# A change to a kernel

A Trainium2 kernel in raw Bass. Each change is traced through the code before it is run; then its result is given, and at the end why.

## The inputs

From the reference program:

~~~python
D_MODEL = 2048
BATCH = 1
SEQ = 512
DEPTH = 1
DEC_BATCH = 8
DEC_SEQ = 1
PAST_LEN = 2048
PAGE_SIZE = 128
D_ATT = D_MODEL // 2
D_LRU = D_MODEL - D_ATT
HEAD_DIM = 128
N_ATT_HEADS = D_ATT // HEAD_DIM
N_LRU_BLOCKS = 8
LRU_BLOCK = D_LRU // N_LRU_BLOCKS
CONV_W = 4
LRU_C = 8.0
D_FF = 4 * D_MODEL
Q_BLOCK = 128
D_IN_COLS = 3 * D_ATT + N_ATT_HEADS + 2 * D_LRU
EPS = 1e-6
NEG_INF = -1e30
kernel_name = 'hymba_rglru_fox_decode_step'
~~~

The reference program's inputs, by name, type and shape:

~~~text
x_prompt: float32 [1, 512, 2048]
x_sample: float32 [8, 1, 2048]
cache_k: float32 [1, 160, 128, 8, 128]
cache_v: float32 [1, 160, 128, 8, 128]
cache_logf: float32 [1, 160, 128, 8]
state_conv: float32 [1, 8, 3, 1024]
state_h: float32 [1, 8, 1024]
page_table: int32 [8, 16]
g_mix: float32 [1, 2048]
w_in: float32 [1, 2048, 5128]
b_f: float32 [1, 8]
w_conv: float32 [1, 4, 1024]
b_conv: float32 [1, 1024]
w_gate_a: float32 [1, 8, 128, 128]
b_gate_a: float32 [1, 1024]
w_gate_x: float32 [1, 8, 128, 128]
b_gate_x: float32 [1, 1024]
lru_lambda: float32 [1, 1024]
g_att_out: float32 [1, 1024]
g_lru_out: float32 [1, 1024]
w_out: float32 [1, 2048, 2048]
g_ffn: float32 [1, 2048]
w_up: float32 [1, 2048, 8192]
w_down: float32 [1, 8192, 2048]
g_final: float32 [2048]
~~~

## The kernel

This version passes the check below. Parts that the changes do not touch are left out, as marked.

~~~python
from contextlib import ExitStack
import concourse.bass as bass
from concourse import mybir
F32 = mybir.dt.float32
F32R = mybir.dt.float32r
I32 = mybir.dt.int32
U32 = mybir.dt.uint32
ALU = mybir.AluOpType
ACT = mybir.ActivationFunctionType
AX = mybir.AxisListType
RED = bass.bass_isa.ReduceOp
P = 128
EPS = 1e-6
NEG = -1e30
LRU_C = 8.0
def hymba_step(nc, x_prompt, x_sample, cache_k, cache_v, cache_logf, state_conv, state_h, page_table,
               g_mix, w_in, b_f, w_conv, b_conv, w_gate_a, b_gate_a, w_gate_x, b_gate_x, lru_lambda,
               g_att_out, g_lru_out, w_out, g_ffn, w_up, w_down, g_final,
               y_prompt, y_sample, new_k_p, new_v_p, new_f_p, new_conv_p, new_h_p,
               new_k_s, new_v_s, new_f_s, new_conv_s, new_h_s):
    SEQ, D = x_prompt.shape[1], x_prompt.shape[2]
    NB = x_sample.shape[0]
    T = SEQ + NB
    HT = T // 2
    HB = SEQ - HT
    KD = D // P
    NH, HD = cache_k.shape[3], cache_k.shape[4]
    DA = NH * HD
    NL = (D - DA) // P
    NPG = page_table.shape[1]
    FF = w_up.shape[2]
    CW = w_conv.shape[1]
    TT = SEQ // P
    SCALE = float(HD) ** -0.5
    CH = 8
    NC = FF // P // CH
    NKS, NVS = 4, 4
    NHH = NH // 2
    LAG = 6
    assert HD == P and NH == NL == NB == CH == 8 and KD == 16 and T % 4 == 0 and NPG % 4 == 0 and TT == 4
    w_in_v = w_in[0].rearrange("(k p) c -> p k c", p=P)
    w_out_v = w_out[0].rearrange("(k p) c -> p k c", p=P)
    w_up_v = w_up[0].rearrange("(k p) c -> p k c", p=P)
    w_down_v = w_down[0].rearrange("(g k p) c -> g p k c", p=P, k=CH)
    k_pages = cache_k[0].rearrange("g p h d -> g p (h d)")
    v_pages = cache_v[0].rearrange("g p h d -> g p (h d)")
    COL_F, COL_X, COL_G = 3 * DA, 3 * DA + NH, 3 * DA + NH + NL * P
    U_Q, U_L = 1, 1 + NH
    U_O = U_L + 4 * NH
    U_F = U_O + KD
    UC = 2 * CH
    TC = CH + 2 * CH
    N_UNITS = U_F + NC * UC
    R_CONV, R_BCONV = 0, CW * NL
    R_BA, R_BX, R_LAM = R_BCONV + NL, R_BCONV + 2 * NL, R_BCONV + 3 * NL
    R_GATT, R_GLRU = R_LAM + NL, R_LAM + 2 * NL
    R_GMIX = R_GLRU + NL
    R_GFFN, R_GFIN = R_GMIX + KD, R_GMIX + 2 * KD
    assert R_GFIN + KD == P
    xT_spill = nc.dram_tensor("xT_spill", [P, KD, T], F32, kind="Internal").ap()
    with ExitStack() as ctx:
        def sb(name, shape, dt=F32, scope=ctx):
            return scope.enter_context(nc.sbuf_tensor(name, shape, dt))
        def sem(name):
            return ctx.enter_context(nc.semaphore(name))
        PS = ctx.enter_context(nc.psum_tensor("PS", [P, 8, 512], F32))
        A = sb("A", [P, KD, T])
        RAW = sb("RAW", [P, 2, 2048])
        WH = [sb(f"WH{s}", [P, 2048], F32R) for s in range(2)]
        WL = [sb(f"WL{s}", [P, 2048], F32R) for s in range(2)]
        ident = sb("ident", [P, P])
        ones = sb("ones", [P, P])
        PRM = sb("PRM", [P, P])
        first_scope, mix_scope, ffn_scope, x_scope = ExitStack(), ExitStack(), ExitStack(), ExitStack()
        XH = sb("XH", [P, KD, T], F32R, x_scope)
        XL = sb("XL", [P, KD, T], F32R, x_scope)
        loop_scope = ExitStack()
        PGT = sb("PGT", [1, NB * NPG], I32, loop_scope)
        SUF = sb("SUF", [P, NH, NB, NPG], scope=loop_scope)
        maskneg = sb("maskneg", [P, P], scope=loop_scope)
        FT = sb("FT", [P, TT, NH], scope=loop_scope)
        LS = sb("LS", [P, TT + 2, NH], scope=loop_scope)
        CPOS = sb("CPOS", [P, NL], scope=loop_scope)
        CNEG = sb("CNEG", [P, NL], scope=loop_scope)
        H0 = sb("H0", [P, NL, NB], scope=loop_scope)
        CST = sb("CST", [P, NL, NB * (CW - 1)], scope=loop_scope)
        XT = sb("XT", [P, TT, D], scope=first_scope)
        XS = sb("XS", [NB, D], scope=first_scope)
        PRW = sb("PRW", [P, P], scope=first_scope)
        XN0 = sb("XN0", [P, 2, T], scope=first_scope)
        RS0 = sb("RS0", [P, T], scope=first_scope)
        DG = sb("DG", [P, TT, P], scope=first_scope)
        DGS = sb("DGS", [NB, NB], scope=first_scope)
# ... lines 94 to 96 left out
        LG = sb("LG", [P, P, NH], scope=first_scope)
        LT = sb("LT", [P, NH, P], scope=first_scope)
        MT = sb("MT", [P, NH, P], scope=first_scope)
        SHW = sb("SHW", [NB, NL * P], scope=first_scope)
        SCW = sb("SCW", [NB * (CW - 1), NL * P], scope=first_scope)
        YH = sb("YH", [NH, T], scope=first_scope)
        IDX = sb("IDX", [P, 1], U32, first_scope)
        TOT = sb("TOT", [P, NH], scope=first_scope)
# ... lines 105 to 107 left out
        YF = sb("YF", [P, TT + 2, NH], scope=first_scope)
        Z0, Z1, Z2 = (sb(f"Z{n}", [P, TT + 2, NH], scope=first_scope) for n in range(3))
        BF = sb("BF", [NH, 1], scope=first_scope)
        first_scope.close()
        KR = sb("KR", [P, NKS, NH * HD], scope=mix_scope)
        VR = sb("VR", [P, NVS, NHH * HD], scope=mix_scope)
        QB = sb("QB", [P, NH * HD], scope=mix_scope)
        QCOL = sb("QCOL", [P, NH], scope=mix_scope)
        GW = sb("GW", [P, 2, P], scope=mix_scope)
        qcur = sb("qcur", [P, SEQ], scope=mix_scope)
        kT = sb("kT", [P, SEQ], scope=mix_scope)
        AV = sb("AV", [P, NHH * HD], scope=mix_scope)
        ktok = qcur[:, :].rearrange("p (j d) -> p j d", j=TT)
        vtok = sb("vtok", [P, TT, HD], scope=mix_scope)
        PR = sb("PR", [P, 1280], scope=mix_scope)
        vT = PR[:, 0:SEQ]
        PT = sb("PT", [P, 1280], scope=mix_scope)
        XC = sb("XC", [P, T], scope=mix_scope)
        XW = sb("XW", [P, CW - 1 + SEQ + NB * CW], scope=mix_scope)
        SC = sb("SC", [P, NH, NPG], scope=mix_scope)
        KS = sb("KS", [P, NH, NB], scope=mix_scope)
        VS = sb("VS", [P, NH, NB], scope=mix_scope)
        MX = sb("MX", [P, NH, NB], scope=mix_scope)
        M8 = sb("M8", [P, NH], scope=mix_scope)
        MALL = sb("MALL", [P, NH], scope=mix_scope)
        NM = sb("NM", [P, TT], scope=mix_scope)
        NMS = sb("NMS", [P, TT], scope=mix_scope)
        SUMS = sb("SUMS", [P, TT], scope=mix_scope)
        RSUM = sb("RSUM", [P, TT], scope=mix_scope)
        HALL = sb("HALL", [P, 1 + NB, NL], scope=mix_scope)
        CVALL = sb("CVALL", [P, (1 + NB) * (CW - 1), NL], scope=mix_scope)
        mix_scope.close()
        loop_scope.close()
        kr = KR[:, :, :].rearrange("p s f -> p (s f)")
        NSQ, NXN, NRS, NMEAN = (kr[:, 0:2 * T].rearrange("p (s t) -> p s t", s=2), kr[:, 2 * T:4 * T].rearrange("p (s t) -> p s t", s=2),
                 kr[:, 4 * T:6 * T].rearrange("p (s t) -> p s t", s=2), kr[:, 6 * T:7 * T])
        DEN = kr[:, 7 * T:7 * T + NH * NB].rearrange("p (h b) -> p h b", h=NH)
        PVS = kr[:, 7 * T + NH * NB:7 * T + 2 * NH * NB].rearrange("p (h b) -> p h b", h=NH)
        KROW = VR[0:NB, 0:2, :].rearrange("p s f -> p (s f)")
        VROW = VR[0:NB, 2:4, :].rearrange("p s f -> p (s f)")
        SQ = sb("SQ", [P, 2, T], scope=ffn_scope)
        ACC = sb("ACC", [P, T], scope=ffn_scope)
        GA = sb("GA", [P, 2, T], scope=ffn_scope)
        RS = sb("RS", [P, T], scope=ffn_scope)
        RT = sb("RT", [P, 2, T], scope=ffn_scope)
        HF = sb("HF", [P, 2, T], scope=ffn_scope)
        MS = sb("MS", [P, TT + 1], scope=ffn_scope)
        RK = sb("RK", [P, TT + 1], scope=ffn_scope)
        HH = sb("HH", [P, CH, T], F32R, ffn_scope)
        HL = sb("HL", [P, CH, T], F32R, ffn_scope)
        ffn_scope.close()
        x_scope.close()
        YT = sb("YT", [P, TT, D])
        YS = sb("YS", [NB, D])
# ... lines 162 to 180 left out
        cum_ps, suf_ps, cum_ready = sem("cum_ps"), sem("suf_ps"), sem("cum_ready")
        logf_out, pgt_in = sem("logf_out"), sem("pgt_in")
        qcol_ready, qb_ps, qb_ready = sem("qcol_ready"), sem("qb_ps"), sem("qb_ready")
        k_full = [sem(f"k_full{s}") for s in range(NKS)]
        v_full = [sem(f"v_full{s}") for s in range(NVS)]
        v_used0 = sem("v_used0")
        v_acc, v_summed = sem("v_acc"), sem("v_summed")
        pool_prod, k_scored, v_used = sem("pool_prod"), sem("k_scored"), sem("v_used")
        dve_prod = sem("dve_prod")
        qdf_ready, s_done, nm_ready, exp_done = sem("qdf_ready"), sem("s_done"), sem("nm_ready"), sem("exp_done")
# ... lines 191 to 211 left out
        def at(n, half):
            return n % 2, n // 2 + half
        def out_of_banks(t):
            return [(tile_out[0], (t + 1) // 2), (tile_out[1], t // 2)]
        def one(i):
            return bass.ds(i, 1)
        def pair_view(pair):
            return PS[:, 2 * pair:2 * pair + 2, 0:HT]
        S_AT = [(4, 0), (4, 128), (5, 0), (6, 0)]
        P_AT = [0, 128, 384, 768]
        PT_BANK = [(4, 0), (5, 0), (6, 0), (6, 256)]
        PT_AT = [0, 512, 896, 1152]
        K_Q = NPG // 4
# ... lines 225 to 230 left out
        def _(sp):
            def load_unit(n, half, src, peeled=False):
                slot, w = at(n, half)
                if not peeled:
                    sp.wait_ge(lo_done, 2 * w + slot - 1)
                for part in range(2):
                    load_part(slot, src, part)
            def load_part(slot, src, part):
                raw = RAW[:, slot, :].rearrange("p (k c) -> p k c", c=src.shape[2])
                n = src.shape[1] // 2
                ks = slice(part * n, (part + 1) * n)
                sp.dma_start(raw[:, ks, :], src[:, ks, :]).then_inc(raw_full[slot], 16)
            def cols(view, c):
                return view[:, :, bass.ds(c, P)]
# ... lines 245 to 248 left out
            for j in range(TT):
                sp.dma_start(XT[:, j, :], x_prompt[0, j * P:(j + 1) * P, :]).then_inc(x_in[j], 16)
                for src, r in rows[3 * j:3 * j + 3]:
                    n = src.shape[0] * src.shape[1] // P
                    sp.dma_start(PRW[r:r + n, :], src.rearrange("a (n q) -> (a n) q", q=P)).then_inc(table_in, 16)
            load_unit(0, 0, cols(w_in_v, COL_F), True)
            sp.wait_ge(ss0_ready, 1)
            load_unit(1, 0, cols(w_in_v, 0), True)
            load_unit(2, 0, cols(w_in_v, P))
            sp.dma_start(PGT[:, :], page_table.rearrange("(a b) n -> a (b n)", a=1)).then_inc(pgt_in, 16)
            sp.wait_ge(x_ready[0], KD // 2)
            sp.wait_ge(x_ready[1], KD // 2)
# ... lines 261 to 263 left out
            sp.dma_start(SCW[:, :], state_conv[0].rearrange("b j c -> (b j) c")).then_inc(setup_in, 16)
            sp.dma_start(BF[:, :], b_f.rearrange("a h -> h a")).then_inc(bf_in, 16)
            load_unit(3, 0, cols(w_in_v, 2 * P))
            with sp.Fori(1, (NH - 2) // 2) as j:
                load_unit(2, j, cols(w_in_v, P * (2 * j + 1)))
                load_unit(3, j, cols(w_in_v, P * (2 * j + 2)))
            load_unit(U_Q + NH - 1, 0, cols(w_in_v, P * (NH - 1)))
            load_unit(U_L, 0, cols(w_in_v, DA))
            load_unit(U_L + 1, 0, cols(w_in_v, 2 * DA))
            sp.wait_ge(logf_ready, 1)
            sp.dma_start(new_f_p[0, 0].rearrange("(j p) h -> p j h", p=P), LS[:, 0:TT, :]).then_inc(logf_out, 16)
            sp.dma_start(new_f_s[0, :, 0, :], LS[0:NB, TT, :]).then_inc(logf_out, 16)
            sp.wait_ge(cum_ready, 3)
            sp.wait_ge(state_ready, 2)
            sp.wait_ge(pgt_in, 16)
            def step(i, head, prev, nxt, first_v=False):
                for q in range(4):
                    if head:
                        src = [lambda: cols(w_in_v, COL_X + P * i), lambda: cols(w_in_v, COL_G + P * i),
                               lambda: cols(w_in_v, DA + P * (i + 1)) if nxt else cols(w_out_v, 0),
                               lambda: cols(w_in_v, 2 * DA + P * (i + 1)) if nxt else cols(w_out_v, P)][q]()
                        slot, w = at(U_L + 2 + q, 2 * i)
                    if head and q == 1:
                        if prev:
                            sp.wait_ge(gates_ps, i)
                        sp.dma_start(GW[:, 0, :], w_gate_a[0, one(i), :, :].rearrange("a p c -> p (a c)")).then_inc(gw_full, 16)
                        sp.dma_start(GW[:, 1, :], w_gate_x[0, one(i), :, :].rearrange("a p c -> p (a c)")).then_inc(gw_full, 16)
                    for part in range(4):
                        if head:
                            if part == 0:
                                sp.wait_ge(lo_done, 2 * w + slot - 1)
                            if part % 2 == 0:
                                load_part(slot, src, part // 2)
                        if prev:
                            b = K_Q * q + part
                            value_half(i - 1, b, 1, first_v)
                            if b % 2:
                                value_half(i - 1, b, 0, first_v)
                            elif b >= LAG:
                                if head or b - LAG < NPG // 2:
                                    value_half(i - 1, b - LAG, 0, first_v)
                            elif not first_v:
                                value_half(i - 2, b + NPG - LAG, 0, False)
            def value_half(h, b, half, first):
                g = page(h, b)
                slot = b % 2 if half else 2 + b % 2
                if not first or b >= 2:
                    if half:
                        sp.wait_ge(v_used, NPG * h + b - 1)
                    else:
                        sp.wait_ge(v_used0 if b % 2 else v_acc, NPG // 2 * h + b // 2)
                sp.dma_start(VR[:, slot, :],
                             v_pages[one(g), :, half * NHH * HD:(half + 1) * NHH * HD].rearrange("a p f -> p (a f)"))\
                  .then_inc(v_full[slot], 16)
            def page(i, b):
                return sp.value_load(PGT[0:1, one(i * NPG + b)], min_val=0, max_val=cache_k.shape[1] - 1)
            step(0, True, False, True)
            step(1, True, True, True, True)
            with sp.Fori(2, NB - 1) as i:
                step(i, True, True, True)
            step(NB - 1, True, True, False)
            step(NB, False, True, False)
            for slot, b, used, count in last_halves:
                g = page(NB - 1, b)
                sp.wait_ge(used, count)
                sp.dma_start(VR[:, slot, :], v_pages[one(g), :, 0:NHH * HD].rearrange("a p f -> p (a f)")).then_inc(v_full[slot], 16)
            sp.wait_ge(xn_ready, KD + NL)
            sp.dma_start(A[:, NH:KD, :], xT_spill[:, NH:KD, :]).then_inc(respilled, 16)
            sp.wait_ge(tail_rows, 1)
            hr = (CW - 1) * NL
            sp.dma_start(new_h_p[0].rearrange("a (n q) -> (a n) q", q=P), QB[0:NL, 0:P]).then_inc(tail_out, 16)
            sp.dma_start(new_h_s[0].rearrange("a (n q) -> (a n) q", q=P), QB[NL:NL * (NB + 1), 0:P]).then_inc(tail_out, 16)
# ... lines 336 to 368 left out
        def _(pool):
# ... lines 370 to 378 left out
            pool.wait_ge(xs_t, 1)
            pool.affine_select(out=low[:, :], in_=ones[:, :], compare_op=ALU.is_gt, fill=0.0, base=0,
                               pattern=[[-1, P]], channel_multiplier=1).then_inc(masks_ready, 1)
            pool.affine_select(out=tri[:, :], in_=ones[:, :], compare_op=ALU.is_ge, fill=0.0, base=0,
                               pattern=[[1, P]], channel_multiplier=-1).then_inc(masks_ready, 1)
            later_v = later[:, :].rearrange("p (b n) -> p b n", b=NB)
            pool.wait_ge(masks_ready, 2)
            pool.affine_select(out=later_v, in_=low[:, :].rearrange("p (b n) -> p b n", b=NB), compare_op=ALU.is_gt,
                               fill=0.0, base=NPG, pattern=[[NPG, NB], [0, NPG]], channel_multiplier=-1)\
                .then_inc(masks_ready, 1)
            pool.dma_start(IDX[:, :], page_table.rearrange("b (n a) -> (b n) a", a=1).bitcast(U32)).then_inc(gather_in, 16)
            pool.wait_ge(gather_in, 16)
            pool.indirect_dma_start(LG[:, :, :].rearrange("p k h -> p (k h)"), None,
                                    cache_logf[0].rearrange("g k h -> g (k h)"),
                                    bass.IndirectOffsetOnAxis(ap=IDX[:, 0:1], axis=0)).then_inc(gather_in, 16)
            def load_keys(i, b):
                g = pool.value_load(PGT[0:1, one(i * NPG + b)], min_val=0, max_val=cache_k.shape[1] - 1)
                pool.dma_start(KR[:, b % NKS, :], k_pages[one(g), :, :].rearrange("a p f -> p (a f)")).then_inc(k_full[b % NKS], 16)
            def step(i, first, last):
                for m in range(NPG // 2):
                    def loads():
                        for b in (2 * m + 2, 2 * m + 3):
                            if last and b >= NPG:
                                continue
                            if not first or b >= NKS:
                                pool.wait_ge(k_scored, NPG * i + b - NKS + 1)
                            load_keys(i, b)
                    loads()
                    if m == 0:
                        pool.wait_ge(qb_ready, i + 1)
                    b = 2 * m + 1
                    pool.wait_ge(k_full[b % NKS], 16 * (NPG // NKS * i + b // NKS + 1))
                    pool.tensor_tensor(KR[:, b % NKS, :], KR[:, b % NKS, :], QB[:, :], ALU.mult).then_inc(pool_prod, 1)
                pool.wait_ge(m8_ready, i + 1)
                pool.sem_inc(m8_seen, 1)
                pool.partition_all_reduce(MALL[:, :], M8[:, :], P, RED.max).then_inc(mall_ready, 1)
            pool.wait_ge(cum_ready, 3)
            pool.wait_ge(state_ready, 2)
            pool.wait_ge(pgt_in, 16)
            load_keys(0, 0)
            load_keys(0, 1)
            step(0, True, False)
            with pool.Fori(1, NB - 1) as i:
                step(i, False, False)
            step(NB - 1, False, True)
            def accumulate(n):
                with pool.Fori(0, KD // 2) as j:
                    for s in range(2):
                        g = KD * n + 2 * j + s
                        pool.wait_ge(acc_sq, g + 1)
                        pool.wait_ge(acc_used, g + 2)
                        pool.tensor_tensor(ACC[:, :], ACC[:, :], SQ[:, s, :], ALU.add).then_inc(acc_used, 1)
            pool.wait_ge(xl_ready, 2 * KD)
            pool.wait_ge(tail_out, 7 * 16)
            pool.wait_ge(k_out, 16 * NH)
            pool.wait_ge(v_out, 16 * NH)
            pool.wait_ge(logf_out, 2 * 16)
            pool.memset(ACC[:, :], 0.0).then_inc(acc_used, 2)
            accumulate(0)
            pool.wait_ge(ss_done, 3)
# ... lines 439 to 442 left out
        def _(act):
            def split_hi(n, half, tiles=None, peeled=False):
                slot, w = at(n, half)
                act.wait_ge(raw_full[slot], 32 * (w + 1))
                if not peeled:
                    act.wait_ge(tile_done, 2 * w + slot - 1 if tiles is None else tiles)
                nc.scalar.activation(WH[slot][:, :], RAW[:, slot, :], ACT.Copy).then_inc(hi_done, 1)
            def tile_wait(n, half):
                slot, w = at(n, half)
                act.wait_ge(tile_done, 2 * w + slot + 1)
                return slot
            def squares(base, k0, k1, SQ):
                for k in range(k0, k1):
                    if base + k >= 2:
                        act.wait_ge(sq_used, base + k - 1)
                    nc.scalar.activation(SQ[:, k % 2, :], A[:, k, :], ACT.Square).then_inc(sq_ready, 1)
            def root(g, dst, banks, tiles):
                act.wait_ge(ss_done, g)
                nc.scalar.activation(dst.rearrange("p (a t) -> p a t", a=2), PS[:, banks:banks + 2, 0:HT],
                                     ACT.Sqrt, scale=1.0 / (P * tiles), bias=EPS).then_inc(root_ready, 1)
            def hi_parts(base, k0, k1, XN):
                with act.Fori(k0 // 2, k1 // 2) as j:
                    for s in range(2):
                        act.wait_ge(xn_ready, base + 2 * j + s + 1)
                        nc.scalar.activation(XH[:, one(2 * j + s), :], XN[:, s, :], ACT.Copy).then_inc(xh_ready, 1)
# ... lines 468 to 481 left out
            def x_out(k):
                act.wait_ge(x_t, k + 1)
                nc.scalar.activation(A[:, k, 0:SEQ], PS[:, 4, :], ACT.Copy).then_inc(x_ready[0], 1)
# ... lines 485 to 494 left out
            for k in range(KD):
                if k % 2 == 0 and k + 8 < KD:
                    x_out(k + 8)
                if k == 4:
# ... lines 499 to 501 left out
            def query_out(n, half, k):
                slot = tile_wait(n, half)
                nc.scalar.activation(A[:, one(k), :].rearrange("p a (c t) -> p (a c) t", c=2),
                                     pair_view(slot), ACT.Copy).then_inc(tile_out[slot], 1)
# ... lines 506 to 545 left out
            def softmax(h):
                act.wait_ge(nm_ready, h + 1)
                for t in range(TT):
                    bank, c = S_AT[t]
                    n = (t + 1) * P
                    ins = nc.scalar.activation(PR[:, P_AT[t]:P_AT[t] + n], PS[:, bank, c:c + n], ACT.Exp,
                                               scale=SCALE, bias=NMS[:, t:t + 1], accum_out=SUMS[:, t:t + 1])
                ins.then_inc(exp_done, 1)
            def transposed(h):
                for n, (c0, c1, bank) in enumerate(((0, 512, 4), (512, 896, 5), (896, 1280, 6))):
                    act.wait_ge(pt_ps, 3 * h + n + 1)
                    nc.scalar.activation(PT[:, c0:c1], PS[:, bank, 0:c1 - c0], ACT.Copy).then_inc(pt_ready, 1)
            def attended(h):
                act.wait_ge(att_ps, h + 1)
                nc.scalar.activation(A[:, one(h), 0:SEQ].rearrange("p a t -> p (a t)"), PS[:, 4, :], ACT.Copy)\
                    .then_inc(att_ready, 1)
            def rows_out(full, dst, samples, i):
                nc.scalar.activation(dst[:, 0:HT], PS[:, 2 * full, 0:HT], ACT.Copy)
                nc.scalar.activation(dst[:, HT:SEQ], PS[:, 2 * full + 1, 0:HB], ACT.Copy)
                nc.scalar.activation(samples[:, one(i), :].rearrange("p a b -> p (a b)"), PS[:, 2 * full + 1, HB:HT], ACT.Copy)\
                    .then_inc(tile_out[full], 1)
            def step(i, head, prev):
                def broadcast_query():
                    if head:
                        act.wait_ge(qb_ps, i + 1)
                        if prev:
                            act.wait_ge(k_scored, NPG * i)
                        nc.scalar.activation(QB[:, :].rearrange("p (a n) -> p a n", a=2), PS[:, 4:6, :], ACT.Copy,
                                             scale=SCALE).then_inc(qb_ready, 1)
                def next_hi():
                    if head:
                        split_hi(U_L + 1, 2 * i)
                if prev:
                    gates(i - 1, next_hi, broadcast_query)
                else:
                    next_hi()
                    broadcast_query()
                if head:
                    slot = tile_wait(U_L, 2 * i)
                    split_hi(U_L + 2, 2 * i)
                    if prev:
                        act.wait_ge(s_done, i)
                    rows_out(slot, kT, KS, i)
                if prev:
                    softmax(i - 1)
                if prev:
                    transposed(i - 1)
                if head:
                    rows_out(tile_wait(U_L + 1, 2 * i), vT, VS, i)
                    split_hi(U_L + 3, 2 * i)
                if prev:
                    attended(i - 1)
                if head:
                    slot = tile_wait(U_L + 2, 2 * i)
                    if prev:
                        act.wait_ge(lru_done, i)
                    W3 = CW - 1
                    nc.scalar.activation(XW[:, W3:W3 + HT], PS[:, 2 * slot, 0:HT], ACT.Copy)
                    nc.scalar.activation(XW[:, W3 + HT:W3 + SEQ], PS[:, 2 * slot + 1, 0:HB], ACT.Copy)
                    nc.scalar.activation(XW[:, W3 + SEQ:].rearrange("p (b j) -> p b j", j=CW)[:, :, W3],
                                         PS[:, 2 * slot + 1, HB:HT], ACT.Copy).then_inc(tile_out[slot], 1)
                    split_hi(U_L + 4, 2 * i)
                    for tr, tok, ready, stored, bank, dst in ((ktr_ps, ktok, ktok_ready, k_out, 5, new_k_p),
                                                              (vtr_ps, vtok[:, :, :], vtok_ready, v_out, 6, new_v_p)):
                        act.wait_ge(tr, i + 1)
                        if prev:
                            act.wait_ge(stored, 16 * i)
                        nc.scalar.activation(tok, PS[:, bank, :].rearrange("p (j d) -> p j d", j=TT), ACT.Copy)\
                            .then_inc(ready, 1)
                        act.wait_ge(ready, i + 1)
                        act.dma_start(dst[0, 0, :, one(i), :].rearrange("(j p) a d -> p j (a d)", p=P), tok)\
                            .then_inc(stored, 16)
                    act.wait_ge(shifted, i + 1)
                    nc.scalar.activation(SUF[:, :, one(i), :].rearrange("p h a n -> p h (a n)"), SC[:, :, :], ACT.Exp)\
                        .then_inc(pp_ready, 1)
                    slot = tile_wait(U_L + 3, 2 * i)
                    nc.scalar.activation(PT[:, T:2 * T].rearrange("p (a t) -> p a t", a=2), pair_view(slot),
                                         ACT.Gelu_apprx_tanh).then_inc(tile_out[slot], 1)
            step(0, True, False)
            with act.Fori(1, NH) as i:
                step(i, True, True)
            step(NH, False, True)
            act.wait_ge(k_scored, NPG * NB)
            act.wait_ge(lru_done, NL)
            squares(-NH, NH, KD, NSQ)
# ... lines 631 to 647 left out
            def square_out(n, k, s, tile, tile_half):
                slot, w = at(tile, tile_half)
                act.wait_ge(tile_out[slot], w + 1)
                act.wait_ge(acc_used, KD * n + k + 1)
                nc.scalar.activation(SQ[:, s, :], A[:, one(k), :].rearrange("p a t -> p (a t)"), ACT.Square).then_inc(acc_sq, 1)
# ... lines 653 to 664 left out
            def up(c, j, first=False):
                for s in range(2):
                    split_hi(U_F + 1 + s, c * (UC // 2) + j, TC * c + 2 * j + (U_F + s))
                    if first and s == 0:
                        root(3, RS[:, :], 4, KD)
                    slot, w = at(U_F + s, c * (TC // 2) + j)
                    act.wait_ge(tile_out[slot], w + 1)
                    act.wait_ge(hl_ready, CH * c + 2 * j + s + 1)
                    nc.scalar.activation(HF[:, s, :], RT[:, s, :], ACT.Square)
                    act.drain()
                    nc.scalar.activation(HH[:, one(2 * j + s), :].rearrange("p a t -> p (a t)"), HF[:, s, :], ACT.Copy)\
                        .then_inc(h_ready, 1)
            def chunk(c, first=False):
                if first:
                    up(c, 0, True)
                with act.Fori(1 if first else 0, CH // 2) as j:
                    up(c, j)
                with act.Fori(0, CH // 2) as j:
                    for s in range(2):
                        split_hi(U_F + CH + 1 + s, c * (UC // 2) + j, TC * c + 4 * j + (U_F + CH + 2 * s))
# ... lines 685 to 689 left out
            def y_rows(k):
                act.wait_ge(y_t, k + 3)
                nc.scalar.activation(YT[:, :, k * P:(k + 1) * P], PS[:, 4, :].rearrange("p (j f) -> p j f", j=TT), ACT.Copy)\
                    .then_inc(yt_ready[0], 1)
            def ys_rows(k):
                bank = 6 + k % 4 // 2
                act.wait_ge(y_t, k + 4)
                nc.scalar.activation(YS[:, k * P:(k + 2) * P], PS[0:NB, bank, 0:2 * P], ACT.Copy).then_inc(ys_ready[bank - 6], 1)
            for k in range(KD):
                if k % 2 == 0 and k < KD - 2:
                    n = k // 2
                    split_hi(U_F + CH + 1 + n, (NC - 1) * (UC // 2), TC * (NC - 1) + U_F + CH + 2 * n)
# ... lines 702 to 707 left out
                if k % 4 == 3:
                    ys_rows(k - 3)
                if k % 4 == 1 and k > 1:
                    ys_rows(k - 3)
            act.wait_ge(tok_ms, 1)
# ... lines 713 to 723 left out
        def _(dve):
            V = nc.vector
            def split_lo(n, half):
                slot, w = at(n, half)
                dve.wait_ge(hi_done, 2 * w + slot + 1)
                V.tensor_tensor(WL[slot][:, :], RAW[:, slot, :], WH[slot][:, :].bitcast(F32), ALU.subtract)\
                    .then_inc(lo_done, 1)
            def tile_wait(n, half):
                slot, w = at(n, half)
                dve.wait_ge(tile_done, 2 * w + slot + 1)
                return slot
            def inverse(y, m):
                V.reciprocal(y, y)
                dve.drain()
                V.tensor_tensor(m, m, y, ALU.mult)
                dve.drain()
                V.scalar_tensor_tensor(m, m, -0.5, y, ALU.mult, ALU.mult)
                dve.drain()
                return V.scalar_tensor_tensor(y, m, 1.5, y, ALU.add, ALU.mult)
            def inverse_root(g, y, m, banks, tiles):
                dve.wait_ge(root_ready, g)
                V.tensor_scalar(m.rearrange("p (a t) -> p a t", a=2), PS[:, banks:banks + 2, 0:HT], 1.0 / (P * tiles), EPS,
                                ALU.mult, ALU.add).then_inc(ms_read, 1)
                return inverse(y, m)
            def add_tile(k, tile, tile_half):
                slot = tile_wait(tile, tile_half)
                a = A[:, one(k), :].rearrange("p a (c t) -> p (a c) t", c=2)
                V.tensor_tensor(a, pair_view(slot), a, ALU.add).then_inc(tile_out[slot], 1)
# ... lines 752 to 766 left out
            def x_out(k):
                dve.wait_ge(x_t, k + 1)
                V.tensor_copy(A[:, k, 0:SEQ], PS[:, 5, :]).then_inc(x_ready[1], 1)
# ... lines 770 to 848 left out
            def score(i, pages):
                for b in pages:
                    if b % 2:
                        dve.wait_ge(pool_prod, NPG // 2 * i + b // 2 + 1)
                    else:
                        dve.wait_ge(k_full[b % NKS], 16 * (NPG // NKS * i + b // NKS + 1))
                        V.tensor_tensor(KR[:, b % NKS, :], KR[:, b % NKS, :], QB[:, :], ALU.mult).then_inc(dve_prod, 1)
                        dve.wait_ge(dve_prod, NPG // 2 * i + b // 2 + 1)
                    V.tensor_reduce(SC[:, :, b], KR[:, b % NKS, :].rearrange("p (h d) -> p h d", h=NH), AX.X, ALU.add)\
                        .then_inc(k_scored, 1)
            def add_values(h, pages, first=False):
                for b in pages:
                    if b == 0:
                        dve.wait_ge(pp_ready, h + 1)
                        if not first:
                            dve.wait_ge(v_summed, h)
                    else:
# ... lines 866 to 875 left out
            def recurrence(h, meanwhile):
                R, I, TH, U = PR[:, 0:T], PR[:, T:2 * T], PT[:, 0:T], XW[:, CW - 1:CW - 1 + T]
# ... lines 878 to 896 left out
            def conv(i):
# ... lines 898 to 911 left out
                V.tensor_copy(CVALL[:, CW - 1:, one(i)].rearrange("p (b j) a -> p b (j a)", b=NB), tails[:, :, 1:CW])\
                    .then_inc(conv_done, 1)
            def step(i, head, prev, older=True):
                h = i - 1
                def add(pages):
                    if prev:
                        add_values(h, pages, not older)
                def add_older(pages):
                    if prev and older:
                        add_values(h - 1, pages)
                if head:
                    if not prev:
                        split_lo(U_L + 1, 0)
                        for s, v in out_of_banks(U_L):
# ... lines 926 to 928 left out
                add_older([10])
                if prev:
                    recurrence(h, lambda: split_lo(U_L + 1, 2 * i) if head else None)
                    V.tensor_tensor(PT[:, 0:SEQ].rearrange("p (j k) -> p j k", j=TT), ident[:, :].unsqueeze(1).to_broadcast([P, TT, P]),
                                    FT[:, :, one(h)].to_broadcast([P, TT, P]), ALU.mult)
                    dve.wait_ge(k_out, 16 * i)
                    V.tensor_copy(qcur[:, :], A[:, one(h), 0:SEQ].rearrange("p a t -> p (a t)")).then_inc(qdf_ready, 1)
                add_older([12])
                if head:
                    dve.wait_ge(qb_ready, i + 1)
                    score(i, range(0, 2))
                add_older([14])
                if head:
                    score(i, range(2, 4))
                    split_lo(U_L + 2, 2 * i)
                if prev:
                    dve.wait_ge(s_done, h + 1)
                    for t in range(TT):
# ... lines 947 to 949 left out
                    V.tensor_scalar(NMS[:, :], NM[:, :], SCALE, None, ALU.mult).then_inc(nm_ready, 1)
                if head:
                    score(i, range(4, 6))
                add([0])
                if prev:
                    dve.wait_ge(exp_done, h + 1)
                    V.reciprocal(RSUM[:, :], SUMS[:, :])
# ... lines 957 to 960 left out
                    ins.then_inc(p_norm, 1)
                if head:
                    score(i, range(6, 8))
                add([2])
                if head:
                    if prev:
                        score(i, range(8, 10))
                    split_lo(U_L + 3, 2 * i)
                    if not prev:
                        score(i, range(8, 10))
                add([4])
                if head:
                    score(i, range(10, 12))
                add([6])
                if head:
                    if prev:
                        score(i, range(12, 14))
                    conv(i)
                    split_lo(U_L + 4, 2 * i)
                    if not prev:
                        score(i, range(12, 14))
                if head:
                    score(i, range(14, NPG))
                    dve.drain()
# ... lines 985 to 989 left out
                    V.tensor_tensor(SC[:, :, :], SC[:, :, :], MALL[:, :].unsqueeze(2).to_broadcast([P, NH, NPG]), ALU.subtract)\
                        .then_inc(shifted, 1)
                if head:
                    add([8])
            step(0, True, False)
            step(1, True, True, False)
            with dve.Fori(2, NH) as i:
                step(i, True, True)
            step(NH, False, True)
            dve.wait_ge(pp_ready, NB)
            V.tensor_reduce(DEN[:, :, :], SUF[:, :, :, :], AX.X, ALU.add)
# ... lines 1001 to 1056 left out
            def up(c, j, first=False):
                for s in range(2):
                    split_lo(U_F + 1 + s, c * (UC // 2) + j)
                    if first and s == 0:
                        inverse_root(3, RS[:, :], GA[:, 0, :], 4, KD)
                        dve.drain()
# ... lines 1063 to 1070 left out
            def chunk(c, first=False):
                if first:
                    up(c, 0, True)
                with dve.Fori(1 if first else 0, CH // 2) as j:
                    up(c, j)
                with dve.Fori(0, CH // 2) as j:
                    for s in range(2):
                        split_lo(U_F + CH + 1 + s, c * (UC // 2) + j)
                        for m in range(2):
                            add_tile(4 * j + 2 * s + m, U_F + CH + 2 * s + m, c * (TC // 2) + 2 * j)
# ... lines 1081 to 1085 left out
            def y_rows(k):
                dve.wait_ge(y_t, k + 3)
                V.tensor_copy(YT[:, :, k * P:(k + 1) * P], PS[:, 5, :].rearrange("p (j f) -> p j f", j=TT)).then_inc(yt_ready[1], 1)
            V.memset(MS[:, :], 1.0)
            for k in range(KD):
                if k % 2 == 0 and k < KD - 2:
                    split_lo(U_F + CH + 1 + k // 2, (NC - 1) * (UC // 2))
                add_tile(k, U_F + CH + k, (NC - 1) * (TC // 2))
# ... lines 1094 to 1109 left out
        def _(pe):
            mm = nc.tensor.matmul
            def products(xh, xl, wh, wl, dsts, kts, insert={}, first=True, last=True, ready=None):
                for n, k in enumerate(kts):
                    if ready and n in ready:
# ... lines 1115 to 1125 left out
                return ins
            def unit(n, half, tile, tile_half, insert={}, kts=range(KD), first=True, last=True, ready=None):
                slot, w = at(n, half)
                pair, tw = at(tile, tile_half)
# ... lines 1130 to 1137 left out
                for f in insert.get(2 * KD - 1, ()):
                    f()
            def unit_pair(n, kts, base, first=True, last=True, lag=4):
                for t in range(len(kts) + lag):
                    for m, i in ((n, t), (n + 1, t - lag)):
                        if 0 <= i < len(kts):
                            unit(m, 0, m, 0, kts=[kts[i]], ready={0: (xl_ready, base + kts[i] + 1)},
                                 first=first and i == 0, last=last and i == len(kts) - 1)
            def norm_sums(base, k0, k1, SQ, banks):
                for k in range(k0, k1):
                    pe.wait_ge(sq_ready, base + k + 1)
                    for c in range(2):
                        ins = mm(PS[:, banks + c, 0:HT], ones[:, :], SQ[:, k % 2, c * HT:(c + 1) * HT],
                                 start=k == k0, stop=k == k1 - 1)
                    ins.then_inc(sq_used, 1)
                pe.wait_ge(sq_used, base + k1)
                pe.sem_inc(ss_done, 1)
# ... lines 1155 to 1216 left out
            def value(h, b, n):
                half, m = n // NHH, n % NHH
                slot = b % 2 if half else 2 + b % 2
                first = b == 0 and n == NHH
                if first:
                    pe.wait_ge(pp_ready, h + 1)
                if m == 0:
                    pe.wait_ge(v_full[slot], 16 * (NPG // 2 * h + b // 2 + 1))
                ins = mm(PS[:, 7, one(NH * h + n)], VR[:, slot, m * HD:(m + 1) * HD], SUF[:, n, one(h), b],
                         start=first and isinstance(h, int) and h == 0, stop=b == NPG - 1 and half == 1, skip_group_check=True)
                if m == NHH - 1:
                    ins.then_inc(v_used if half else v_used0, 1)
            def sum_values(h, pages=None):
                pe.wait_ge(v_acc, pages or NPG // 2 * (h + 1))
                for n in range(NHH):
                    ins = mm(PS[:, 7, one(NH * h + n)], AV[:, n * HD:(n + 1) * HD], ones[:, 0:1], start=False, stop=True,
                             skip_group_check=True)
                ins.then_inc(v_summed, 1)
            def scores(h):
                pe.wait_ge(qdf_ready, h + 1)
                for t in range(TT):
                    bank, c = S_AT[t]
                    n = (t + 1) * P
                    dst = PS[:, bank, c:c + n]
                    mm(dst, qcur[:, t * P:(t + 1) * P], kT[:, 0:n], start=True, stop=False)
                    mm(dst, ones[:, :], PT[:, 0:n], start=False, stop=False)
                    ins = mm(dst[:, n - P:n], ident[:, :], maskneg[:, :], start=False, stop=True)
                ins.then_inc(s_done, 1)
            def transpose_probs(h):
                pe.wait_ge(p_norm, h + 1)
                for j in range(TT):
                    bank, c = PT_BANK[j]
                    for t in range(j, TT):
                        ins = tr(PS[:, bank, c + (t - j) * P:c + (t - j + 1) * P],
                                 PR[:, P_AT[t] + j * P:P_AT[t] + (j + 1) * P], ident[:, :])
                    if j != 2:
                        ins.then_inc(pt_ps, 1)
            def attend(h):
                pe.wait_ge(vtok_ready, h + 1)
                for j in range(TT):
                    pe.wait_ge(pt_ready, 3 * h + min(j + 1, 3))
                    ins = mm(PS[:, 4, j * P:SEQ], vtok[:, j, :], PT[:, PT_AT[j]:PT_AT[j] + (TT - j) * P],
                             start=j == 0, stop=j == TT - 1)
                ins.then_inc(att_ps, 1)
            def last_sums():
# ... lines 1262 to 1278 left out
                norm_sums(-NH, NH, KD, NSQ, 0)
            def step(i, head, prev, sums=True):
                def queries():
                    pe.wait_ge(qcol_ready, i + 1)
                    if prev:
                        pe.wait_ge(sig_done, i)
                    for n in range(NH):
                        ins = mm(PS[:, 4 + n // 4, n % 4 * P:(n % 4 + 1) * P], QCOL[:, n:n + 1].to_broadcast([P, P]), ident[:, :],
                                 start=True, stop=True)
                    ins.then_inc(qb_ps, 1)
                def head_scores():
                    if head:
                        pe.wait_ge(qb_ready, i + 1)
                    scores(i - 1)
                def rows():
                    pe.wait_ge(tile_out[1], at(U_L, 2 * i)[1] + 1)
                    if prev:
                        pe.wait_ge(pt_ready, 3 * i)
                    for j in range(TT):
                        ins = tr(PS[:, 5, j * P:(j + 1) * P], kT[:, j * P:(j + 1) * P], ident[:, :])
                    ins.then_inc(ktr_ps, 1)
                    pe.wait_ge(tile_out[0], at(U_L + 1, 2 * i)[1] + 1)
                    for j in range(TT):
                        ins = tr(PS[:, 6, j * P:(j + 1) * P], vT[:, j * P:(j + 1) * P], ident[:, :])
                    ins.then_inc(vtr_ps, 1)
# ... lines 1304 to 1313 left out
                def places(q, n):
                    f = []
                    if prev and n % 8 < (NH if n // 8 % 2 else NHH):
                        f.append(lambda: value(i - 1, K_Q * q + n // 8, (n + NHH) % NH))
                    if (q, n) in extra:
                        f.append(extra[q, n])
                    return f
# ... lines 1321 to 1370 left out
            def residual_sums():
                pe.wait_ge(acc_used, KD + 2)
                pe.wait_ge(ms_read, 2)
                for c in range(2):
                    ins = mm(PS[:, 4 + c, 0:HT], ones[:, :], ACC[:, c * HT:(c + 1) * HT], start=True, stop=True)
                ins.then_inc(ss_done, 1)
            def up(c, j, first=False):
                for s in range(2):
                    if first and s == 0:
                        unit(U_F, 0, U_F, 0, {9: [residual_sums]}, ready={k: (xl_ready, 2 * KD + k + 1) for k in range(KD)})
                    else:
                        unit(U_F + s, c * (UC // 2) + j, U_F + s, c * (TC // 2) + j)
# ... lines 1383 to 1395 left out
            def chunk(c, first=False):
                if first:
                    up(c, 0, True)
                with pe.Fori(1 if first else 0, CH // 2) as j:
                    up(c, j)
                if not (isinstance(c, int) and c == NC - 1):
                    with pe.Fori(0, CH // 2) as j:
                        down(c, j)
            def y_rows(j, n):
                bank = 6 + n // 2
                pe.wait_ge(yn_ready, 4 * j + n + 1)
                if not (isinstance(j, int) and 4 * j + n < 2):
                    pe.wait_ge(yt_ready[n % 2], 2 * j + n // 2)
                if n % 2 == 0 and not (isinstance(j, int) and j == 0):
                    pe.wait_ge(ys_ready[bank - 6], j)
                tr(PS[0:NB, bank, (n % 2) * P:(n % 2 + 1) * P], GA[:, n % 2, SEQ:T], ident[:, :])
                for t in range(TT):
                    ins = tr(PS[:, 4 + n % 2, t * P:(t + 1) * P], GA[:, n % 2, t * P:(t + 1) * P], ident[:, :])
                ins.then_inc(y_t, 1)
# ... lines 1415 to 1429 left out
_INS = ['x_prompt', 'x_sample', 'cache_k', 'cache_v', 'cache_logf', 'state_conv', 'state_h', 'page_table',
        'g_mix', 'w_in', 'b_f', 'w_conv', 'b_conv', 'w_gate_a', 'b_gate_a', 'w_gate_x', 'b_gate_x', 'lru_lambda',
        'g_att_out', 'g_lru_out', 'w_out', 'g_ffn', 'w_up', 'w_down', 'g_final']
def kernel(**inputs):
# ... lines 1434 to 1437 left out
    B, S, D = a['x_prompt'].shape
    NB, S1 = a['x_sample'].shape[:2]
    L, _, _, H, HD = a['cache_k'].shape
# ... lines 1441 to 1445 left out
    args = [nc.dram_tensor(f"in_{n}", a[n].shape, mybir.dt.from_np(a[n].dtype), kind="ExternalInput").ap() for n in _INS]
    args += [nc.dram_tensor(f"out_{i}", s, F32, kind="ExternalOutput").ap() for i, s in enumerate(outs)]
# ... lines 1448 to 1451 left out
~~~

## The check

Each version is built for the chip and then run in the instruction-level simulator with its race detector on. The run must end, and the outputs must be finite and agree with the reference within bounds. A version can fail by a data race, a semaphore race, a deadlock, NaN or inf, wrong values, a read of memory that it has not written, or a refusal by the build. The simulator fills memory that was never written with NaN and refuses most reads of bytes that still belong to an earlier tile.

## Change 1, to the kernel above

~~~diff
--- before.py
+++ after.py
@@ -276,6 +276,11 @@
             sp.wait_ge(cum_ready, 3)
             sp.wait_ge(state_ready, 2)
             sp.wait_ge(pgt_in, 16)
+            def load_keys(i, b, first=False):
+                g = page(i, b)
+                if not first or b >= NKS:
+                    sp.wait_ge(k_scored, NPG * i + b - NKS + 1)
+                sp.dma_start(KR[:, b % NKS, :], k_pages[one(g), :, :].rearrange("a p f -> p (a f)")).then_inc(k_full[b % NKS], 16)
             def step(i, head, prev, nxt, first_v=False):
                 for q in range(4):
                     if head:
@@ -294,6 +299,8 @@
                                 sp.wait_ge(lo_done, 2 * w + slot - 1)
                             if part % 2 == 0:
                                 load_part(slot, src, part // 2)
+                        if head and q:
+                            load_keys(i, K_Q * q + part, not prev)
                         if prev:
                             b = K_Q * q + part
                             value_half(i - 1, b, 1, first_v)
@@ -304,6 +311,9 @@
                                     value_half(i - 1, b - LAG, 0, first_v)
                             elif not first_v:
                                 value_half(i - 2, b + NPG - LAG, 0, False)
+                if head and nxt:
+                    for b in range(NKS):
+                        load_keys(i + 1, b)
             def value_half(h, b, half, first):
                 g = page(h, b)
                 slot = b % 2 if half else 2 + b % 2
@@ -317,6 +327,8 @@
                   .then_inc(v_full[slot], 16)
             def page(i, b):
                 return sp.value_load(PGT[0:1, one(i * NPG + b)], min_val=0, max_val=cache_k.shape[1] - 1)
+            for b in range(NKS):
+                load_keys(0, b, True)
             step(0, True, False, True)
             step(1, True, True, True, True)
             with sp.Fori(2, NB - 1) as i:
@@ -391,19 +403,8 @@
             pool.indirect_dma_start(LG[:, :, :].rearrange("p k h -> p (k h)"), None,
                                     cache_logf[0].rearrange("g k h -> g (k h)"),
                                     bass.IndirectOffsetOnAxis(ap=IDX[:, 0:1], axis=0)).then_inc(gather_in, 16)
-            def load_keys(i, b):
-                g = pool.value_load(PGT[0:1, one(i * NPG + b)], min_val=0, max_val=cache_k.shape[1] - 1)
-                pool.dma_start(KR[:, b % NKS, :], k_pages[one(g), :, :].rearrange("a p f -> p (a f)")).then_inc(k_full[b % NKS], 16)
-            def step(i, first, last):
+            def step(i):
                 for m in range(NPG // 2):
-                    def loads():
-                        for b in (2 * m + 2, 2 * m + 3):
-                            if last and b >= NPG:
-                                continue
-                            if not first or b >= NKS:
-                                pool.wait_ge(k_scored, NPG * i + b - NKS + 1)
-                            load_keys(i, b)
-                    loads()
                     if m == 0:
                         pool.wait_ge(qb_ready, i + 1)
                     b = 2 * m + 1
@@ -414,13 +415,8 @@
                 pool.partition_all_reduce(MALL[:, :], M8[:, :], P, RED.max).then_inc(mall_ready, 1)
             pool.wait_ge(cum_ready, 3)
             pool.wait_ge(state_ready, 2)
-            pool.wait_ge(pgt_in, 16)
-            load_keys(0, 0)
-            load_keys(0, 1)
-            step(0, True, False)
-            with pool.Fori(1, NB - 1) as i:
-                step(i, False, False)
-            step(NB - 1, False, True)
+            with pool.Fori(0, NB) as i:
+                step(i)
             def accumulate(n):
                 with pool.Fori(0, KD // 2) as j:
                     for s in range(2):
~~~

### Trace

1. The hunks in order.
 - SP: new `load_keys(i, b, first)`; touches PGT, KR slot `b % NKS`, `k_scored` and `k_full`.
 - SP `step`: for `head and q`, loads key page 4q+part ahead of the value loads.
 - SP `step` end: with `head and nxt`, loads pages 0..3 of sample i+1.
 - SP before `step(0)`: loads pages 0..3 of sample 0.
 - Pool: `load_keys` and `loads()` removed, with their `k_scored` waits; `step(i)` keeps the odd products and the all-reduce.
 - Pool: `pgt_in` wait and peeled steps removed; one `Fori(0, NB)`.

2. Coverage. NPG=16, K_Q=4, NKS=4, NB=8. Sample 0: pages 0..3 before the step, 4..15 in q=1..3. Sample 1: 0..3 at the end of step 0, 4..15 in step 1. Sample 4: the same within the Fori. Sample 7: 0..3 at the end of step 6; `step(NB - 1, True, True, False)` has `head`, so 4..15 load and nothing for sample 8. `step(NB, False, ...)` loads none. PGT index is at most 127. `page` is defined after `load_keys` but before its first call.

3. Slot reuse. Page 4 of sample i waits `k_scored` >= 16i+1, so page 0's reduce has completed. Page 0 of i+1 waits 16i+13, which is page 12's reduce. Pages 0..3 of sample 0 go unwaited into empty slots. An odd page's Pool product precedes the reduce by `pool_prod`; an even one by `dve_prod`. Every last reader and writer is therefore ordered before the new DMA.

4. Semaphores. Each slot has its own `k_full`, and its next load starts only after the previous page was scored, so two DMAs never share one in flight. The Trainium skill's DMA page warns of a count met by another DMA's partial increments; that needs two in flight on the semaphore. Readers wait 16*(4i+b//4+1): page 5 of sample 0 waits 32 on slot 1, its second load. The order across the handover is carried by the semaphore, not by queue order.

5. Waits lost on Pool. `pgt_in` guarded Pool's PGT reads, which are gone; SP keeps `sp.wait_ge(pgt_in, 16)`. Pool's `k_scored` waits protected its own DMAs; its product is now ordered by `k_full`, whose DMA followed `k_scored`. QB is read after `qb_ready` i+1, and ACT rewrites it after `k_scored` 16i. MALL is rewritten only after the next `m8_ready`. The Fori uses the expressions already used with a register.

6. KR's first write. KR starts the mix scope, where XT starts the first scope: 16 KiB over half of XT. Is XT still read? SP passed `x_ready` 8 and 8, then `cum_ready` 3 and `state_ready` 2, the two gates Pool used. All the transposes of XT are behind `x_ready`. Pool's lines 370 to 378 are left out and not guessed at.

7. Now SP is one in-order stream: can a `k_scored` wait hold a load that the score needs? Step 0 first; no values there. Key 4 (q=1) needs page 0, thus `qb_ready` 1, which depends on units already loaded. Key 8 needs page 4, after `split_lo(U_L + 2)`, loaded in q=0. Key 12 comes after the `lo_done` wait for U_L+3, whose raw was complete at q=1 part 2. Pages 12..15 follow conv(0) and `split_lo(U_L + 4)`, loaded in q=2 before key 10. No cycle.

8. Middle step, i=4, q=1 part 0. SP already waits `gates_ps` and `lo_done` for U_L+1 there. Key 4 needs page 0 scored: DVE does `add_older([10])`, recurrence, qdf, `add_older([12])`, then score. Values 10 and 12 of head 2 were loaded in q=0 (b=0 and b=2). `add_older([14])` comes after page 1, and value 14 loads right after key 4. Key 6 needs page 2, after add 14: that value is already issued. Key 7 needs page 3.

9. The remaining question in q=1: page 0 needs `qb_ready`, hence PE `queries()`. PE places value pages 4q+n//8 within unit q. If `queries` stood inside unit 1 behind value page 4, key 4 would wait on a value that SP issues afterwards. The place table, lines 1304 to 1313, is left out. Printed lines bound it: before this change value (h,0) at b=6 waits `v_acc` 8h, meaning add 14, which follows page 0. So `queries` precedes value page 7. `gates_ps` must precede value page 4, since SP waits for it first, and `queries` needs only `sig_done` and `qcol_ready` beyond that. Unit 0 is the natural place, but this is not proved.

10. q=2. Key 8 needs page 4: `split_lo(U_L + 2)` and `s_done`. ACT frees U_L's banks only after `s_done`, and unit U_L+2 uses the same pair, so `scores` must lie before that unit, whose values are pages 8 and up. Key 10 needs page 6: add 0, hence `v_summed` for h. The old value (h,2) at b=8 already waited `v_acc` 8h+1, so `sum_values` stands before value 9, which is issued before key 10. Page 6 also needs `exp_done`, from ACT with no further load. Key 11 needs page 7.

11. q=3. SP waits `lo_done` of U_L+3, which DVE does after scoring pages 8 and 9; their keys were issued in q=2. Key 12 needs page 8 and key 13 page 9, both already past. Value (h,6) waits add 4. Key 14 needs page 10, after add 4, whose value was issued at b=10. Value (h,8) waits add 6, after page 11, whose key was issued in q=2. Key 15 needs page 11.

12. End of step. Keys 0..3 of i+1 need pages 12..15. Pages 14 and 15 follow conv(i) and `split_lo(U_L + 4)`. Conv needs unit U_L+2's tile, and ACT's `attended` before it; even an attend placed in unit 3 needs values up to 15, issued in q=3. SP's next step waited on that same `split_lo(U_L + 4)` anyway: lo_done 14+4i. No DVE work before page 15 needs a load from step i+1.

13. Tail and legality. ACT's first NSQ write over KR waits `k_scored` 128, so every key DMA has landed. The DMAs are plain copies of [128, 1024] fp32, no cast, legal from SP; each engine gets few descriptors.

14. Weighing. Races on KR close by `sp.wait_ge(k_scored, NPG * i + b - NKS + 1)`, and counts close by the per-slot `k_full`. The riskiest new access is key 4 at q=1 ahead of value page 4, which would deadlock only if the unprinted place of `queries` lay in unit 1; the printed waits bound it near unit 0. The forecast is a pass, with a hang as the main alternative.

Verdict before the run: it passes the check (chance of passing: 70 in 100).

### Result

The version passed the check. It also gave the right result on a Trainium2 chip.

## Why change 1 passed

A near version deadlocked:

~~~text
DeadlockException: Deadlock detected!
simulate(): machine quiescent with 41 timeline(s) still parked — deadlock:
  core 0 I-12433: parked on SemWait { wait: SyncWait { sync_type: semaphore, id: 172, ant_name: Some("k_scored"), wait_mode: sem_ge_imm, wait_value: Some(17), wait_reg: None }, receive_overhead_ns: 0 }
  core 0 I-12843: parked on SemWait { wait: SyncWait { sync_type: semaphore, id: 159, ant_name: Some("qb_ready"), wait_mode: sem_ge_reg, wait_value: None, wait_reg: Some("Pool_tmp_3742") }, receive_overhead_ns: 8 }
[cut]
~~~

From that version to this one:

~~~diff
--- before.py
+++ after.py
@@ -295,6 +295,4 @@
                         sp.dma_start(GW[:, 1, :], w_gate_x[0, one(i), :, :].rearrange("a p c -> p (a c)")).then_inc(gw_full, 16)
                     for part in range(4):
-                        if head and K_Q * q + part + NKS < NPG:
-                            load_keys(i, K_Q * q + part + NKS, not prev)
                         if head:
                             if part == 0:
@@ -302,4 +300,6 @@
                             if part % 2 == 0:
                                 load_part(slot, src, part // 2)
+                        if head and q:
+                            load_keys(i, K_Q * q + part, not prev)
                         if prev:
                             b = K_Q * q + part
~~~

It could most easily have broken where SP, which also carries weights and value pages, waits on `k_scored` ahead of loads the score itself needs. `if head and q:` keeps this right: in q=0 SP issues both parts of the first weight unit and all that quarter's value loads without a key wait. Pages 0 to 3 were loaded earlier, so key 4 (q=1) waits only for page 0, `NPG * i + b - NKS + 1`.

The near version started at q=0, part 0, ahead of `load_part`, with page 4. For sample 1 that wait is 16+4-4+1 = 17, the value in the message; no other page gives 17. SP then held back the weights and the value pages of head 0. Pool is parked on `qb_ready`, so the query for that sample had not been broadcast, page 0 could not be scored, and 17 was out of reach.

Likely PE stood in `value` at `pe.wait_ge(v_full[slot], ...)` before `queries`; the place table is left out and the message is cut, so the pair is not named.

The rule comes from the code: SP issues in order, so a wait must not precede a load that its own increment needs. Slot reuse is covered by the same `k_scored` wait, arrival by `k_full` per slot. The chip run also gave the right result.

The trace in hindsight. Step 9 decided it: it asks whether key 4 stands before a value page that `queries` needs, and bounds the place by the earlier wait for value (h,0) at b=6, `v_acc` 8h. Recounted: 16i+13 for page 0 of the next sample, 14+4i for `lo_done`, and 128 for the last `k_scored` all hold. Step 9 left "Unit 0 is the natural place" as a guess on left-out lines; the pass settles that key 4 at q=1 does not block it, and the near run shows that `qb_ready` was not reached with the q=0 loads held back. Steps 6 and 10 also lean partly on left-out lines (the early Pool code, the wait in `unit`); the pass raised no complaint there.

To carry over. When loads with a slot-reuse wait move onto a queue that also feeds weights and values, check for each wait that everything its increment needs was issued earlier on that queue, above all in the first step that has a previous head.
